# A change to a kernel

A Trainium2 kernel in raw Bass. Each change is traced through the code before it is run; then its result is given, and at the end why.

## The inputs

From the reference program:

~~~python
D_MODEL = 1024
BATCH = 1
SEQ = 128
DEPTH = 2
DEC_BATCH = 1
DEC_SEQ = 128
PAST_LEN = 128
F32 = jnp.float32
GRID_W = 64
HEAD_DIM = 64
HEADS_PER_GROUP = D_MODEL // (4 * HEAD_DIM)
MIX_WIDTH = 4 * HEADS_PER_GROUP * HEAD_DIM
WIN_HEADS = HEADS_PER_GROUP
WIN_KV_HEADS = WIN_HEADS // 2
WINDOW = 128
BLOCK = 128
DIFF_HEADS = HEADS_PER_GROUP
DIFF_HALF = HEAD_DIM // 2
MLA_HEADS = HEADS_PER_GROUP
MLA_Q_RANK = 3 * D_MODEL // 16
MLA_KV_RANK = D_MODEL // 8
MLA_NOPE = HEAD_DIM
MLA_ROPE = HEAD_DIM // 2
MLA_VDIM = HEAD_DIM
NA_HEADS = HEADS_PER_GROUP
NA_ROWS = 8
NA_COLS = 16
D_FF = ((8 * D_MODEL // 3 + 127) // 128) * 128
N_EXPERTS = 8
TOP_K = 2
D_FF_EXPERT = 7 * D_MODEL // 2
ROPE_THETA = 10000.0
EPS = 1e-6
NEG_INF = -1e30
DENSE_KEY_LIMIT = 2048
Q_BLOCK = 128
IN_WIDTH = sum(IN_SIZES)
kernel_name = 'hybrid_diffusion_parallel_heads_step'
~~~

The reference program's inputs, by name, type and shape:

~~~text
x_prompt: float32 [1, 128, 1024]
x_sample: float32 [1, 128, 1024]
cache_win_k: float32 [1, 2, 2, 128, 64]
cache_win_v: float32 [1, 2, 2, 128, 64]
cache_diff_k: float32 [1, 2, 4, 128, 64]
cache_diff_v: float32 [1, 2, 4, 128, 64]
cache_mla_ckv: float32 [1, 2, 128, 128]
cache_mla_kpe: float32 [1, 2, 128, 32]
cache_na_k: float32 [1, 2, 4, 128, 64]
cache_na_v: float32 [1, 2, 4, 128, 64]
c: float32 [1, 1024]
c_ctx: float32 [1024]
w_ada: float32 [2, 1024, 6144]
b_ada: float32 [2, 6144]
norm_mix_pre: float32 [2, 1024]
norm_mix_post: float32 [2, 1024]
norm_ffn_pre: float32 [2, 1024]
norm_ffn_post: float32 [2, 1024]
w_in: float32 [2, 1024, 2400]
w_o: float32 [2, 1024, 1024]
win_sink: float32 [2, 4]
diff_lq1: float32 [2, 32]
diff_lk1: float32 [2, 32]
diff_lq2: float32 [2, 32]
diff_lk2: float32 [2, 32]
diff_subln: float32 [2, 64]
mla_q_norm: float32 [2, 192]
mla_kv_norm: float32 [2, 128]
mla_wuq: float32 [2, 192, 384]
mla_wukv: float32 [2, 128, 512]
na_rpb: float32 [2, 4, 15, 31]
ffn_w_gate: float32 [1, 1024, 2816]
ffn_w_up: float32 [1, 1024, 2816]
ffn_w_down: float32 [1, 2816, 1024]
moe_router: float32 [1, 1024, 8]
moe_w_gate: float32 [1, 8, 1024, 3584]
moe_w_up: float32 [1, 8, 1024, 3584]
moe_w_down: float32 [1, 8, 3584, 1024]
~~~

## The kernel

This version passes the check below. Parts that the changes do not touch are left out, as marked.

~~~python
import math
from contextlib import ExitStack
import numpy as np
import concourse.bass as bass
from concourse import mybir
F32 = mybir.dt.float32
F32R = mybir.dt.float32r
I32 = mybir.dt.int32
ALU = mybir.AluOpType
ACT = mybir.ActivationFunctionType
AX = mybir.AxisListType.X
P = 128
D = 1024
KT = D // P
DEPTH = 2
EPS = 1e-6
GRID_W = 64
HD = 64
NA_COLS = 16
RPB_R, RPB_C = 15, 31
IN_W = 2400
FF = 2816
# ... lines 23 to 29 stand in the diff
WIN_N = 480
NWIN = IN_W // WIN_N
NFF = FF // 256
NJ = FE // 512
# ... lines 34 to 36 left out
C_COS64, C_SIN64, C_COS32, C_SIN32, C_REV8, C_NEGH, C_SEL = 768, 832, 896, 928, 960, 968, 970
C_N = C_SEL + 2
# ... lines 39 to 48 left out
def constants():
# ... lines 50 to 60 left out
    for width, cc, sc in ((64, C_COS64, C_SIN64), (32, C_COS32, C_SIN32)):
# ... lines 62 to 67 left out
            c[:, sc + o:sc + o + h] = np.concatenate([-np.sin(ang), np.sin(ang)], 1)
    c[:, C_REV8:C_REV8 + 8] = 8 - np.arange(8)
    for s in range(2):
# ... lines 71 to 85 stand in the diff
    return FFN_U + 3 * NFF if which else wo_u(l, 1) + 2
def bcast_row(src, l, n, parts=P):
    return bass.AP(tensor=src.tensor, offset=l * n, ap=[[0, parts], [1, n]])
def program(nc, ins, outs):
    (x_prompt, x_sample, cwk, cwv, cdk, cdv, cckv, ckpe, cnk, cnv, c_lat, c_ctx, w_ada, b_ada,
     n_mix_pre, n_mix_post, n_ffn_pre, n_ffn_post, w_in, w_o, win_sink, lq1, lk1, lq2, lk2, subln,
     q_norm, kv_norm, wuq_d, wukv_d, rpb, fwg, fwu, fwd, router, mwg, mwu, mwd, consts) = ins
    (y_prompt, y_sample, nwk, nwv, ndk, ndv, nckv, nkpe, nnk, nnv) = outs
    with ExitStack() as ctx:
        def sb(name, shape, dt=F32):
            return ctx.enter_context(nc.sbuf_tensor(name, shape, dt))
        def sem(name):
            return ctx.enter_context(nc.semaphore(name))
        raw = sb("raw", [P, NRAW, UNIT])
        w_hi = sb("w_hi", [P, NSPL, UNIT], F32R)
        w_lo = sb("w_lo", [P, NSPL, UNIT], F32R)
        cst = sb("cst", [P, C_N])
        x = sb("x", [P, 2, D])
# ... lines 104 to 111 stand in the diff
        gcol = sb("gcol", [P, 4, DEPTH, KT])
        stat = sb("stat", [P, 144])
        par = sb("par", [P, R_N])
        small = sb("small", [P, 256])
        otmp = sb("otmp", [P, 256])
# ... lines 117 to 156 left out
        rows_g = region[0:64, 9256:9384]
        rows_b = region[0:96, 9384:9512]
# ... lines 159 to 162 left out
        ps = ctx.enter_context(nc.psum_tensor("ps", [P, 8, 512], F32))
        def ident(n=P):
            return cst[0:n, C_ID:C_ID + n]
        def h_of(l, which):
            return hT if which else hTn
        raw_in = [sem(f"raw_in{i}") for i in range(NRAW)]
        hi_done, lo_done, hi_used, used = sem("hi_done"), sem("lo_done"), sem("unit_hi_used"), sem("unit_used")
        in_cst, in_c, in_g = sem("in_cst"), sem("in_c"), sem("in_g")
        in_x = [sem("in_x0"), sem("in_x1")]
        in_rtr = sem("in_rtr")
# ... lines 173 to 179 stand in the diff
        csq, crs = sem("c_sq"), sem("c_rstd")
        cnorm = sem("c_norm")
        m_done = sem("moe_done")
        qr_ready = sem("qr_ready")
        prep_mm = [sem("prep_mm0"), sem("prep_mm1")]
        prep_evac = [sem("prep_evac0"), sem("prep_evac1")]
        scores, sm_bias, probs_ready, pT, pt_evac, o_mm, o_evac = (sem(n) for n in ("scores", "softmax_bias", "probs_ready", "probs_T", "probs_T_evac", "o_mm", "o_evac"))
        sink_d, sink_e = sem("sink_arg"), sem("sink_exp")
        lam_s, lam_e = sem("lam_sums"), sem("lam_exp")
        dsq, drs, o_ready, oT, o_hi, o_lo = (sem(n) for n in ("diff_sq", "diff_rstd", "o_ready", "o_T", "o_hi", "o_lo"))
        psq, prs, gb, gbs, x_upd = (sem(n) for n in ("post_sq", "post_rstd", "gate_bcast", "gate_bcast_sbuf", "x_updated"))
        f_sil, f_h, f_T, f_hi, f_lo = (sem(n) for n in ("ffn_silu", "ffn_h", "ffn_hT", "ffn_h_hi", "ffn_h_lo"))
        r_mm, r_rowT, r_row, r_diff, r_exp, r_pos, r_ready = (sem(n) for n in ("rt_logits", "rt_rows", "rt_rows_evac", "rt_diff", "rt_exp", "rt_pos", "rt_ready"))
        m_pick, m_gath, m_xhi, m_xlo, m_pw, m_bT, m_back = (sem(n) for n in ("moe_pick", "moe_gather", "moe_x_hi", "moe_x_lo", "moe_pick_w", "moe_back_T", "moe_back"))
        m_sil, m_h, m_T, m_hi, m_lo = (sem(n) for n in ("moe_silu", "moe_h", "moe_hT", "moe_h_hi", "moe_h_lo"))
        m_y0, m_y1, m_c, m_acc = (sem(n) for n in ("moe_y_half0", "moe_y_half1", "moe_comb", "moe_acc"))
        out_ctx = [sem("out_ctx0"), sem("out_ctx1")]
        out_x = sem("out_x")
# ... lines 198 to 205 stand in the diff
            return P * (1 + s)
        def prep_copies(s, step, b):
            nk, k = nk_of(s), keys[s]
            def halves(i, src):
# ... lines 210 to 234 left out
        def proj_copies(s, j):
            src = ps[:, 2 + 2 * (j % 2) + s, :]
# ... lines 237 to 239 left out
            return [(proj[s][:, 0:256].rearrange("p (r g d) -> p r g d", r=2, g=2),
                     src[:, 0:256].rearrange("p (g r d) -> p r g d", r=2, g=2)),
                    (proj[s][:, 256:WIN_N], src[:, 256:WIN_N])]
        def score_view(s):
            if s == 0:
# ... lines 245 to 251 stand in the diff
            return w_lo[:, c % NSPL, n]
# ... lines 253 to 319 stand in the diff
            with sp.If(n > CAP):
                moe_pass(1)
            for s, y in ((0, y_prompt), (1, y_sample)):
                sp.wait_ge(x_upd, 7 + s)
                sp.dma_start(y[0], x[:, s, :]).then_inc(out_x, 16)
            sp.wait_ge(out_x, 32)
            for l in range(DEPTH):
                sp.wait_ge(out_ctx[l], NOUT)
        @block.gpsimd
        def _(pool):
            steps = [0]
            def link(i):
                steps[0] += 1
                i.then_inc(pool_step, 1)
                pool.wait_ge(pool_step, steps[0])
            pool.dma_start(rows_c[0:8, :], c_ctx.rearrange("(k n) -> k n", k=KT)).then_inc(in_c, 16)
            pool.dma_start(rows_c[8:16, :], c_lat[0].rearrange("(k n) -> k n", k=KT)).then_inc(in_c, 16)
            pool.dma_start(cst[:, :], consts).then_inc(in_cst, 16)
            pool.dma_start(x[:, 0, :], x_prompt[0]).then_inc(in_x[0], 16)
            pool.dma_start(x[:, 1, :], x_sample[0]).then_inc(in_x[1], 16)
            for i, v in enumerate((n_mix_pre, n_mix_post, n_ffn_pre, n_ffn_post)):
                pool.dma_start(rows_g[16 * i:16 * i + 16, :], v.rearrange("l (k n) -> (l k) n", k=KT)).then_inc(in_g, 16)
            pool.dma_start(rows_b, b_ada.rearrange("l (k n) -> (l k) n", n=P)).then_inc(in_g, 16)
# ... lines 343 to 360 left out
            def layer_loads(l):
# ... lines 362 to 374 left out
                for i in range(2):
                    src = wuq_d[l, 96 * i:96 * i + 96, :].rearrange("p (h d) -> p h d", h=4)
# ... lines 377 to 379 left out
                src = wukv_d[l].rearrange("p (h d) -> p h d", h=4)
# ... lines 381 to 385 left out
                for qr in range(2):
                    for kr in range(2):
                        first = (l * 4 * RPB_R + kr - qr + 7) * RPB_C - (GRID_W - 1) + NA_COLS - 1
# ... lines 389 to 391 left out
            def context_outputs(l):
                pool.wait_ge(win_evac[0], NWIN * (l + 1))
# ... lines 394 to 399 left out
            for l in range(DEPTH):
# ... lines 401 to 406 left out
                for s in range(2):
# ... lines 408 to 412 left out
                    pool.tensor_tensor(stat[:, o + 4:o + 6], stat[:, o + 2:o + 4],
                                       cst[:, C_NEGH:C_NEGH + 1].to_broadcast([P, 2]), ALU.pow).then_inc(crs, 1)
# ... lines 415 to 427 left out
            post(1, 1)
        @block.scalar
# ... lines 430 to 441 stand in the diff
                split[0] = max(split[0], end)
            steps = [0]
            def link(i):
                steps[0] += 1
                i.then_inc(act_step, 1)
# ... lines 447 to 458 stand in the diff
                    if q < 2:
                        act.wait_ge(in_x[s], 16)
# ... lines 461 to 463 left out
                for s in range(2):
                    q = 4 * l + 2 * which + s
                    act.wait_ge(nrs, q + 1)
                    act.activation(xn[:, s, :], x[:, s, :], ACT.Copy, scale=stat[:, 3 * q + 2:3 * q + 3]).then_inc(nxn, 1)
            def norm_hi(l, which):
                for s in range(2):
                    act.wait_ge(nh, 4 * l + 2 * which + s + 1)
                    act.activation(x_hi[:, s, :], h_of(l, which)[s], ACT.Copy).then_inc(nhi, 1)
# ... lines 472 to 478 left out
            def exps(l, i):
# ... lines 480 to 483 left out
                for h in range(4):
                    src = probs[:, s, h, 0:nk] if biased else score_view(s)[:, h, :]
# ... lines 486 to 491 left out
            def post_sq(l, which):
                for s in range(2):
                    q = 4 * l + 2 * which + s
                    if q < 6:
                        act.wait_ge(used, y_end(l, which))
                        src, dst = ps[:, 2 + 2 * s:4 + 2 * s, :], junk.rearrange("p (a b) -> p a b", a=2)
                    else:
                        src, dst = acc[s], junk
# ... lines 500 to 506 left out
            def ffn():
# ... lines 508 to 535 left out
            def moe(p):
# ... lines 537 to 543 left out
                def y_half(e):
                    act.wait_ge(used, 42 * e + (b + 42))
                    act.activation(y_sb[:, 0:512], ps[:, 2, :], ACT.Copy).then_inc(m_y0, 1)
                def expert(e, first):
                    n0 = 7 * e + 56 * p
                    hi(7 * e, b)
                    hi(7 * e, b + 1)
                    if not first:
                        y_half(e - 1)
                    for k in range(2, 6):
                        hi(7 * e, b + k)
                    silu(42 * e + (b + 4))
                    hi(7 * e, b + 6)
                    act.wait_ge(m_bT, e + (8 * p + 1))
                    if not first:
                        act.wait_ge(m_c, 2 * e + 16 * p)
                    elif p:
                        act.wait_ge(m_c, 16 * p)
                    act.activation(back, ps[:, 1, 0:256].rearrange("p (s c) -> p s c", s=2), ACT.Copy).then_inc(m_back, 1)
                    h_round(n0)
                    for k in range(3, 6):
                        hi(7 * e, b + 4 + k)
                    silu(42 * e + (b + 8))
                    with act.Fori(2, NJ) as j:
                        for k in range(3):
                            hi(7 * e + (j - 1), b + 4 + k)
                        h_round(n0 + j - 1)
                        for k in range(3, 6):
                            hi(7 * e + (j - 1), b + 4 + k)
                        silu(42 * e + 6 * j + (b + 2))
                    hi(7 * e, b + 40)
                    hi(7 * e, b + 41)
                    h_round(n0 + (NJ - 1))
                    gathered_hi(e + (9 * p + 1))
                gathered_hi(9 * p)
                expert(0, True)
                with act.Fori(1, NE) as e:
# ... lines 581 to 592 stand in the diff
                    act.wait_ge(out_ctx[l - 1], NOUT)
                for j in range(NWIN):
                    split_to(win_u(l, j) + 3)
                    act.wait_ge(used, win_end(l, j))
                    for dst, src in proj_copies(0, j):
                        last = act.activation(dst, src, ACT.Copy)
                    last.then_inc(win_evac[0], 1)
                act.wait_ge(win_evac[0], NWIN * (l + 1))
                for s in range(2):
                    if s:
                        act.wait_ge(win_evac[1], NWIN * (l + 1))
# ... lines 604 to 607 left out
                    if s == 0:
                        act.activation(kp4[0].rearrange("p (h d) -> p h d", h=4),
                                       proj[0][:, KPE:KPE + 32].unsqueeze(1).to_broadcast([P, 4, 32]), ACT.Copy).then_inc(kp4_ready[0], 1)
                act.wait_ge(lam_s, l + 1)
# ... lines 612 to 651 stand in the diff
            n = act.value_load(flag[0:1, 0:1], min_val=0, max_val=2 * P)
            with act.If(n > CAP):
# ... lines 654 to 659 left out
        def _(dve):
            steps, split = [0], [0]
            def link(i):
                steps[0] += 1
                i.then_inc(dve_step, 1)
                dve.wait_ge(dve_step, steps[0])
            def lo(t, c):
                dve.wait_ge(hi_done, 6 * t + (c + 1))
# ... lines 668 to 695 stand in the diff
                    link(dve.tensor_tensor(mtmp[:, :, :], src, b2(bcol[:, l, k, :], 2), ALU.add))
# ... lines 697 to 703 stand in the diff
                    dve.tensor_tensor(gdiag(4 * l + 2 * which + s).rearrange("p (k n) -> p k n", k=KT),
                                      cst[:, C_ID:C_ID + P].unsqueeze(1).to_broadcast([P, KT, P]), b2(g, P),
                                      ALU.mult).then_inc(diag_ready, 1)
# ... lines 707 to 719 stand in the diff
                    dve.wait_ge(nhi, 4 * l + 2 * which + s + 1)
                    dve.tensor_sub(x_lo[:, s, :], h_of(l, which)[s], x_hi[:, s, :]).then_inc(nlo, 1)
# ... lines 722 to 735 left out
            def prep(l, k):
# ... lines 737 to 740 left out
                if step == "BM":
                    mask = cst[:, C_MASK:C_MASK + P].unsqueeze(1).to_broadcast([P, 4, P])
                    dve.tensor_tensor(bm.rearrange("p (h k) -> p h k", h=4), ps[:, b, :].rearrange("p (h k) -> p h k", h=4),
                                      mask, ALU.add).then_inc(prep_evac[1], 1)
# ... lines 745 to 763 left out
            def soft_pre(l, i):
# ... lines 765 to 768 left out
                mx, nb = sm[:, s, 0:4], sm[:, s, 4:8]
# ... lines 770 to 827 left out
            def ffn():
# ... lines 829 to 901 left out
            def moe(p):
# ... lines 903 to 917 left out
                def expert(e, first):
                    n0 = 7 * e + 56 * p
                    lo(7 * e, b)
                    lo(7 * e, b + 1)
                    if not first:
                        y_half(e - 1)
                    for k in range(2, 5):
                        lo(7 * e, b + k)
                    if not first:
                        accumulate(e - 1)
                    lo(7 * e, b + 5)
                    hidden(n0)
                    lo(7 * e, b + 6)
                    lo(7 * e, b + 7)
                    h_rest(n0)
                    dve.wait_ge(m_bT, e + (8 * p + 1))
                    dve.wait_ge(m_gath, e + (9 * p + 1))
                    picks(p, e + 1)
                    lo(7 * e + 1, b + 2)
                    lo(7 * e + 1, b + 3)
                    hidden(n0 + 1)
                    with dve.Fori(2, NJ) as j:
                        for k in range(3):
                            lo(7 * e + (j - 1), b + 4 + k)
                        h_rest(n0 + j - 1)
                        for k in range(3, 6):
                            lo(7 * e + (j - 1), b + 4 + k)
                        hidden(n0 + j)
                    lo(7 * e, b + 40)
                    lo(7 * e, b + 41)
                    h_rest(n0 + (NJ - 1))
                    gathered_lo(e + (9 * p + 1))
                picks(p, 0)
                gathered_lo(9 * p)
                expert(0, True)
                with dve.Fori(1, NE) as e:
                    expert(e, False)
                y_half(NE - 1)
                accumulate(NE - 1)
# ... lines 957 to 969 stand in the diff
                    for dst, src in proj_copies(1, j):
                        last = dve.tensor_copy(dst, src)
                    last.then_inc(win_evac[1], 1)
                dve.wait_ge(win_evac[1], NWIN * (l + 1))
# ... lines 974 to 992 left out
                for i in range(2):
                    o = R_LAM + 64 * i
                    last = dve.tensor_tensor_reduce(out=xn[:, 1, 512 + 32 * i:544 + 32 * i], in0=par[:, o:o + 32], in1=par[:, o + 32:o + 64],
                                                    scale=1.0, scalar=0.0, op0=ALU.mult, op1=ALU.add, accum_out=lam[:, i:i + 1])
                last.then_inc(lam_s, 1)
                dve.wait_ge(lam_e, l + 1)
                link(dve.scalar_tensor_tensor(out=lam[:, 4:5], in0=lam[:, 3:4], scalar=-lam_init, in1=lam[:, 2:3],
                                              op0=ALU.add, op1=ALU.subtract))
# ... lines 1001 to 1020 stand in the diff
                    o4 = xn[:, s, 256:512].rearrange("p (h d) -> p h d", h=4)
                    st = 80 + 12 * n
                    link(dve.tensor_tensor(o4, o4, b2(stat[:, st:st + 4], HD), ALU.mult))
                    dve.tensor_tensor(o4, o4, par[:, R_SUB:R_SUB + 64].unsqueeze(1).to_broadcast([P, 4, HD]),
                                      ALU.mult).then_inc(o_ready, 1)
                for s in range(2):
                    dve.wait_ge(o_hi, 2 * l + s + 1)
# ... lines 1028 to 1037 stand in the diff
                    ffn()
                    residual(0, 1)
            route()
# ... lines 1041 to 1049 left out
        def _(pe):
            def products(t, c, tiles):
                pe.wait_ge(hi_done, 6 * t + (c + 1))
# ... lines 1053 to 1055 left out
                last.then_inc(hi_used, 1)
                pe.wait_ge(lo_done, 6 * t + (c + 1))
                for out, xh, xl, w, start, stop in tiles:
                    last = pe.matmul(out, xh, split_lo(c, w), start=False, stop=stop, skip_group_check=True)
                last.then_inc(used, 1)
            def xcols(s, k):
                return x_hi[:, s, P * k:P * k + P], x_lo[:, s, P * k:P * k + P]
            pe.wait_ge(in_cst, 16)
# ... lines 1064 to 1088 stand in the diff
                for s in range(2):
                    q = 4 * l + 2 * which + s
                    if q >= 2:
                        pe.wait_ge(gbs, q - q % 2)
                    pe.wait_ge(nxn, q + 1)
                    for k in range(KT):
                        last = pe.transpose(ps[:, 2 * s + k // 4, cols(k % 4, P)], xn[:, s, cols(k, P)], ident())
                    last.then_inc(nT, 1)
            def gates(l, which, s):
                q = 4 * l + 2 * which + s
                pe.wait_ge(diag_ready, q + 1)
# ... lines 1100 to 1104 left out
            def prep(l, k):
                for s in range(2):
# ... lines 1107 to 1112 left out
                    elif k == 0:
                        pe.wait_ge(win_evac[s], NWIN * (l + 1))
# ... lines 1115 to 1218 left out
            def attention(l):
                for k in range(np_(1)):
# ... lines 1221 to 1237 stand in the diff
                    if s == 0:
                        pe.wait_ge(pt_evac, 10 * (l + 1))
                    else:
                        pe.wait_ge(o_evac, 10 * (l + 1))
# ... lines 1242 to 1247 stand in the diff
                for j in range(2):
                    for h in range(2):
                        tiles = [(ps[:, 2 + 2 * s + j, :], *xcols(s, 4 * h + k), cols(k, 512), h == 0 and k == 0, h == 1 and k == 3)
# ... lines 1251 to 1308 left out
            def moe(p):
# ... lines 1310 to 1342 left out
                def expert(e, first):
                    n0 = 7 * e + 56 * p
                    pe.wait_ge(m_xhi, e + (9 * p + 1))
                    pe.wait_ge(m_xlo, e + (9 * p + 1))
                    pe.wait_ge(m_sil, n0 + 1)
                    gate_up(7 * e, b, 0)
                    pe.wait_ge(m_h, n0 + 1)
                    gate_up(7 * e, b + 2, 1)
                    if not first:
                        combine(e - 1)
                    for t in range(2):
                        last = pe.transpose(ps[:, 1, cols(t, P)], pickw[:, t, :], ident())
                    last.then_inc(m_bT, 1)
                    pe.wait_ge(m_sil, n0 + 2)
                    gate_up(7 * e, b + 4, 0)
                    hidden_T(n0)
                    gate_up(7 * e + 1, b, 1)
                    if not first:
                        pe.wait_ge(m_acc, 2 * e + 16 * p)
                    elif p:
                        pe.wait_ge(m_acc, 16 * p)
                    down(7 * e + 1, b + 2, n0, first=True)
                    with pe.Fori(2, NJ) as j:
                        pe.wait_ge(m_sil, n0 + j + 1)
                        gate_up(7 * e + (j - 1), b + 4, 0)
                        hidden_T(n0 + j - 1)
                        gate_up(7 * e + j, b, 1)
                        down(7 * e + j, b + 2, n0 + j - 1)
                    hidden_T(n0 + (NJ - 1))
                    gather(e + 1)
                    down(7 * e, b + 40, n0 + (NJ - 1), final=True)
# ... lines 1374 to 1378 left out
                expert(0, True)
                with pe.Fori(1, NE) as e:
# ... lines 1381 to 1403 stand in the diff
                for j in range(NWIN):
                    if j >= 2:
                        for s in range(2):
                            pe.wait_ge(win_evac[s], NWIN * l + j - 1)
# ... lines 1408 to 1413 left out
                ada(l, 20)
                ada(l, 21)
# ... lines 1416 to 1422 stand in the diff
                    pe.wait_ge(f_lo, NFF)
                    pe.wait_ge(f_h, NFF)
# ... lines 1425 to 1453 left out
~~~

## The check

Each version is built for the chip and then run in the instruction-level simulator with its race detector on. The run must end, and the outputs must be finite and agree with the reference within bounds. A version can fail by a data race, a semaphore race, a deadlock, NaN or inf, wrong values, a read of memory that it has not written, or a refusal by the build. The simulator fills memory that was never written with NaN and refuses most reads of bytes that still belong to an earlier tile.

## Change 1, to the kernel above

~~~diff
--- before.py
+++ after.py
@@ -23,7 +23,6 @@
 NE = 8
 FE = 3584
 QR = 192
-CM = 72
 UNIT = 2048
 NRAW = 6
 NSPL = 2
@@ -71,15 +70,41 @@
         c[s, C_SEL + s] = c[s + 2, C_SEL + s] = 1.0
     c[:, C_NEGH] = -0.5
     return c
-BASE = [0, 38 + 3 * NFF]
-FFN_U = BASE[0] + 38
-MOE_U = BASE[1] + 38
-def ada_u(l, c):
-    return BASE[l] + 2 * c + (0 if c < 4 else 2 * NWIN if c < 10 else 2 * NWIN + 4)
+def stream():
+    units = []
+    for l in range(DEPTH):
+        if l == 0:
+            units += [("ada", 0, n) for n in (4, 5, 6, 7, 0, 1, 2, 3)]
+            units += [("win", 0, n) for n in range(2 * NWIN)]
+        else:
+            units += [("win", 1, 0), ("win", 1, 1)]
+            units += [("ada", 1, n) for n in (4, 5, 6, 7, 0, 1, 2, 3)]
+            units += [("win", 1, n) for n in range(2, 2 * NWIN)]
+        units += [("ada", l, n) for n in range(8, 15)]
+        units += [("wo", l, 0), ("wo", l, 1)]
+        units += [("ada", l, n) for n in range(15, 20)]
+        units += [("wo", l, 2), ("wo", l, 3)]
+        units += [("ada", l, n) for n in range(20, 24)]
+        if l == 0:
+            units += [("ffn", 0, n) for n in range(3 * NFF)]
+    return units
+STREAM = stream()
+ADA = [u for u in STREAM if u[0] == "ada"]
+SPLIT = [u for u in STREAM if u[0] != "ada"]
+AT = {u: r for r, u in enumerate(STREAM)}
+FFN_R, FFN_U = AT["ffn", 0, 0], SPLIT.index(("ffn", 0, 0))
+MOE_R, MOE_U = len(STREAM), len(SPLIT)
+SECTIONS = [(l, k) for l in range(DEPTH) for k in (1, 0, 2, 3, 4, 5)]
+def raw_of(c):
+    return AT[SPLIT[c]] if c < MOE_U else c - MOE_U + MOE_R
+def ada_end(l, n):
+    return ADA.index(("ada", l, n)) + 1
+def section_end(l, k):
+    return max(ada_end(l, 4 * k + i) for i in range(4))
 def win_u(l, j):
-    return BASE[l] + 8 + 2 * j
+    return SPLIT.index(("win", l, 0)) + 2 * j
 def wo_u(l, j):
-    return BASE[l] + 20 + 2 * NWIN + 2 * j
+    return SPLIT.index(("wo", l, 0)) + 2 * j
 def win_end(l, j):
     return win_u(l, j) + 2
 def y_end(l, which):
@@ -104,8 +129,7 @@
         xn = sb("xn", [P, 2, D])
         x_hi = sb("x_hi", [P, 2, D], F32R)
         x_lo = sb("x_lo", [P, 2, D], F32R)
-        cond = sb("cond", [P, KT, CM], F32R)
-        mrow = sb("mrow", [4, D])
+        cond = sb("cond", [P, KT, 2])
         mod = sb("mod", [P, DEPTH, 6, KT, 2])
         mtmp = sb("mtmp", [P, KT, 2])
         bcol = sb("bcol", [P, DEPTH, 6, KT])
@@ -173,7 +197,7 @@
         in_layer = [sem("in_layer0"), sem("in_layer1")]
         cond_T, cond_ready = sem("cond_T"), sem("cond_ready")
         qz_zero, cond_silu, init_T, init_cols = sem("qz_zero"), sem("cond_silu"), sem("init_T"), sem("init_cols")
-        row_evac, col_mm, mod_ready, diag_ready = sem("row_evac"), sem("col_mm"), sem("mod_ready"), sem("gate_diag_ready")
+        ada_used, mod_ready, diag_ready = sem("ada_unit_used"), sem("mod_ready"), sem("gate_diag_ready")
         nsq, nrs, nxn, nT, nh, nhi, nlo = (sem(n) for n in ("norm_sq", "norm_rstd", "norm_rows", "norm_T", "norm_h", "norm_hi", "norm_lo"))
         win_evac = [sem("win_evac0"), sem("win_evac1")]
         roped, kp4_ready = sem("roped"), [sem("kp4_ready0"), sem("kp4_ready1")]
@@ -198,8 +222,8 @@
         pool_step, act_step, dve_step = sem("pool_step"), sem("act_step"), sem("dve_step")
         NOUT = 8 * 16
         N_LAYER = (6 + 2 + 6 + 8 + 4) * 16
-        def ada_ps(k):
-            return ps[:, 6, 64 + 16 * k:80 + 16 * k]
+        def ada_ps(l, k):
+            return ps[:, 6 + SECTIONS.index((l, k)) % 2, 0:16]
         def np_(s):
             return len(PREP[s])
         def nk_of(s):
@@ -245,7 +269,7 @@
                 return ps[:, 2, :].rearrange("p (h k) -> p h k", h=4)
             return ps[:, 4:6, :].rearrange("p a (b k) -> p (a b) k", b=2)
         def width(u):
-            return 4 * WIN_N if any(win_u(l, 0) <= u < win_u(l, NWIN) for l in range(DEPTH)) else UNIT
+            return 4 * WIN_N if u < MOE_U and SPLIT[u][0] == "win" else UNIT
         def split_hi(c, n):
             return w_hi[:, c % NSPL, n]
         def split_lo(c, n):
@@ -253,67 +277,112 @@
         block = ctx.enter_context(nc.Block())
         @block.sync
         def _(sp):
-            def load(u, slot, dst, src):
-                if not (isinstance(u, int) and u < NRAW):
-                    sp.wait_ge(lo_done, u - NRAW + 1)
+            def slot_free(r):
+                if r < NRAW:
+                    return
+                before = STREAM[r - NRAW] if r - NRAW < MOE_R else None
+                if before is None:
+                    sp.wait_ge(lo_done, r - NRAW - MOE_R + MOE_U + 1)
+                elif before[0] == "ada":
+                    sp.wait_ge(ada_used, ada_end(*before[1:]))
+                else:
+                    sp.wait_ge(lo_done, SPLIT.index(before) + 1)
+            def fetch(slot, dst, src):
                 sp.dma_start(dst, src).then_inc(raw_in[slot], 16)
-            def load_k(u, src, rows0, cols, col0=0):
-                dst = raw[:, u % NRAW, 0:4 * cols].rearrange("p (k n) -> p k n", k=4)
-                load(u, u % NRAW, dst, src[rows0:rows0 + 512, col0:col0 + cols].rearrange("(k p) n -> p k n", p=P))
-            def ada(l, c):
-                for h in range(2):
-                    load_k(ada_u(l, c) + h, w_ada[l], 512 * h, 512, 512 * c)
-            for l in range(DEPTH):
-                for c in range(4):
-                    ada(l, c)
-                for j in range(NWIN):
-                    for h in range(2):
-                        load_k(win_u(l, j) + h, w_in[l], 512 * h, WIN_N, WIN_N * j)
-                for c in range(4, 10):
-                    ada(l, c)
-                for j in range(2):
-                    for h in range(2):
-                        load_k(wo_u(l, j) + h, w_o[l], 512 * h, 512, 512 * j)
-                for c in range(10, 12):
-                    ada(l, c)
-                if l == 0:
-                    def ffn_gu(u, slot, w, f):
-                        load(u, slot, raw[:, slot, :].rearrange("p (k n) -> p k n", k=KT),
-                             w[0, :, bass.ds(256 * f, 256)].rearrange("(k p) n -> p k n", p=P))
-                    def ffn_d(u, slot, f):
-                        load(u, slot, raw[:, slot, :].rearrange("p (t n) -> p t n", t=2),
-                             fwd[0, bass.ds(256 * f, 256), :].rearrange("(t p) n -> p t n", p=P))
-                    ffn_gu(FFN_U, FFN_U % NRAW, fwg, 0)
-                    ffn_gu(FFN_U + 1, (FFN_U + 1) % NRAW, fwu, 0)
-                    with sp.Fori(0, (NFF - 1) // 2) as i:
-                        for k in range(2):
-                            u, s0 = 6 * i + (FFN_U + 2 + 3 * k), FFN_U + 2 + 3 * k
-                            ffn_gu(u, s0 % NRAW, fwg, 2 * i + (k + 1))
-                            ffn_gu(u + 1, (s0 + 1) % NRAW, fwu, 2 * i + (k + 1))
-                            ffn_d(u + 2, (s0 + 2) % NRAW, 2 * i + k)
-                    ffn_d(FFN_U + 3 * NFF - 1, (FFN_U + 3 * NFF - 1) % NRAW, NFF - 1)
-            def moe_gu(u, slot, w, e, j, h):
-                load(u, slot, raw[:, slot, :].rearrange("p (k n) -> p k n", k=4),
-                     w[0, bass.ds(e, 1), 512 * h:512 * h + 512, bass.ds(512 * j, 512)]
-                     .rearrange("a (k p) n -> p (a k) n", p=P))
-            def moe_d(u, slot, e, j, h):
-                load(u, slot, raw[:, slot, :].rearrange("p (t n) -> p t n", t=2),
-                     mwd[0, bass.ds(e, 1), bass.ds(512 * j + 256 * h, 256), :]
-                     .rearrange("a (t p) n -> p (a t) n", p=P))
+            def rows4(r, src, rows0, cols, col0):
+                slot_free(r)
+                fetch(r % NRAW, raw[:, r % NRAW, 0:4 * cols].rearrange("p (k n) -> p k n", k=4),
+                      src[rows0:rows0 + 512, col0:col0 + cols].rearrange("(k p) n -> p k n", p=P))
+            def ffn_gu(slot, w, f):
+                fetch(slot, raw[:, slot, :].rearrange("p (k n) -> p k n", k=KT),
+                      w[0, :, bass.ds(256 * f, 256)].rearrange("(k p) n -> p k n", p=P))
+            def ffn_d(slot, f):
+                fetch(slot, raw[:, slot, :].rearrange("p (t n) -> p t n", t=2),
+                      fwd[0, bass.ds(256 * f, 256), :].rearrange("(t p) n -> p t n", p=P))
+            def ffn_unit(n):
+                slot_free(FFN_R + n)
+                slot, f, k = (FFN_R + n) % NRAW, (n + 1) // 3, (n + 1) % 3
+                if n < 2:
+                    ffn_gu(slot, (fwg, fwu)[n], 0)
+                elif n == 3 * NFF - 1:
+                    ffn_d(slot, NFF - 1)
+                elif k < 2:
+                    ffn_gu(slot, (fwg, fwu)[k], f)
+                else:
+                    ffn_d(slot, f - 1)
+            for r, (what, l, n) in enumerate(STREAM[:FFN_R]):
+                if what == "ada":
+                    rows4(r, w_ada[l], 512 * (n % 2), 512, 512 * (n // 2))
+                elif what == "win":
+                    rows4(r, w_in[l], 512 * (n % 2), WIN_N, WIN_N * (n // 2))
+                else:
+                    rows4(r, w_o[l], 512 * (n % 2), 512, 512 * (n // 2))
+            for n in range(8):
+                ffn_unit(n)
+            with sp.Fori(1, (NFF - 1) // 2) as i:
+                for k in range(2):
+                    for q in range(3):
+                        n = 2 + 3 * k + q
+                        sp.wait_ge(lo_done, 6 * i + (FFN_U + n - NRAW + 1))
+                        slot = (FFN_R + n) % NRAW
+                        if q < 2:
+                            ffn_gu(slot, (fwg, fwu)[q], 2 * i + (k + 1))
+                        else:
+                            ffn_d(slot, 2 * i + k)
+            ffn_unit(3 * NFF - 1)
+            for r, (what, l, n) in list(enumerate(STREAM))[FFN_R + 3 * NFF:]:
+                if what == "ada":
+                    rows4(r, w_ada[l], 512 * (n % 2), 512, 512 * (n // 2))
+                elif what == "win":
+                    rows4(r, w_in[l], 512 * (n % 2), WIN_N, WIN_N * (n // 2))
+                else:
+                    rows4(r, w_o[l], 512 * (n % 2), 512, 512 * (n // 2))
+            def moe_gu(slot, w, e, j, h):
+                fetch(slot, raw[:, slot, :].rearrange("p (k n) -> p k n", k=4),
+                      w[0, bass.ds(e, 1), 512 * h:512 * h + 512, bass.ds(512 * j, 512)]
+                      .rearrange("a (k p) n -> p (a k) n", p=P))
+            def moe_d(slot, e, j, h):
+                fetch(slot, raw[:, slot, :].rearrange("p (t n) -> p t n", t=2),
+                      mwd[0, bass.ds(e, 1), bass.ds(512 * j + 256 * h, 256), :]
+                      .rearrange("a (t p) n -> p (a t) n", p=P))
             def moe_pass(p):
                 b = MOE_U + p * 42 * NE
-                with sp.Fori(0, NE) as e:
+                def free(t, c):
+                    sp.wait_ge(lo_done, 6 * t + (c - NRAW + 1))
+                def expert(e, first):
                     for k, w in ((0, mwg), (2, mwu)):
                         for h in range(2):
-                            moe_gu(42 * e + (b + k + h), (b + k + h) % NRAW, w, e, 0, h)
-                    with sp.Fori(1, NJ) as j:
+                            if first:
+                                slot_free(raw_of(b + k + h))
+                            else:
+                                free(7 * e, b + k + h)
+                            moe_gu(raw_of(b + k + h) % NRAW, w, e, 0, h)
+                    def block(j, first):
                         for k, w in ((0, mwg), (2, mwu)):
                             for h in range(2):
-                                moe_gu(42 * e + 6 * j + (b - 2 + k + h), (b + 4 + k + h) % NRAW, w, e, j, h)
+                                c = b + 4 + k + h
+                                if first:
+                                    slot_free(raw_of(c))
+                                else:
+                                    free(7 * e + (j - 1), c)
+                                moe_gu(raw_of(c) % NRAW, w, e, j, h)
                         for h in range(2):
-                            moe_d(42 * e + 6 * j + (b + 2 + h), (b + 8 + h) % NRAW, e, j - 1, h)
+                            c = b + 8 + h
+                            if first:
+                                slot_free(raw_of(c))
+                            else:
+                                free(7 * e + (j - 1), c)
+                            moe_d(raw_of(c) % NRAW, e, j - 1, h)
+                    if first:
+                        block(1, True)
+                    with sp.Fori(2 if first else 1, NJ) as j:
+                        block(j, False)
                     for h in range(2):
-                        moe_d(42 * e + (b + 40 + h), (b + 40 + h) % NRAW, e, NJ - 1, h)
+                        free(7 * e, b + 40 + h)
+                        moe_d(raw_of(b + 40 + h) % NRAW, e, NJ - 1, h)
+                expert(0, True)
+                with sp.Fori(1, NE) as e:
+                    expert(e, False)
             moe_pass(0)
             sp.wait_ge(r_ready, 1)
             n = sp.value_load(flag[0:1, 0:1], min_val=0, max_val=2 * P)
@@ -430,12 +499,13 @@
         def _(act):
             split = [0]
             def hi(t, c):
-                act.wait_ge(raw_in[c % NRAW], 16 * t + 16 * (c // NRAW + 1))
+                r = raw_of(c)
+                act.wait_ge(raw_in[r % NRAW], 16 * t + 16 * (r // NRAW + 1))
                 n = c - NSPL + 1
                 if n > 0:
                     act.wait_ge(hi_used, 6 * t + n)
                     act.wait_ge(lo_done, 6 * t + n)
-                act.activation(split_hi(c, slice(0, width(c))), raw[:, c % NRAW, 0:width(c)], ACT.Copy).then_inc(hi_done, 1)
+                act.activation(split_hi(c, slice(0, width(c))), raw[:, r % NRAW, 0:width(c)], ACT.Copy).then_inc(hi_done, 1)
             def split_to(end):
                 for u in range(split[0], end):
                     hi(0, u)
@@ -447,12 +517,6 @@
                 act.wait_ge(act_step, steps[0])
             act.wait_ge(in_c, 32)
             act.activation(rows_s, rows_c, ACT.Silu).then_inc(cond_silu, 1)
-            def rows(l, c):
-                n = 6 * l + c // 2
-                if c % 2 == 0 and n:
-                    act.wait_ge(col_mm, n)
-                act.wait_ge(used, ada_u(l, c) + 2)
-                act.activation(mrow[:, 512 * (c % 2):512 * (c % 2) + 512], ps[0:4, 7, :], ACT.Copy).then_inc(row_evac, 1)
             def norm_rows(l, which):
                 for s in range(2):
                     q = 4 * l + 2 * which + s
@@ -581,12 +645,7 @@
                     expert(e, False)
                 y_half(NE - 1)
             for l in range(DEPTH):
-                if l == 0:
-                    split_to(2)
                 norm_rows(l, 0)
-                for c in range(4):
-                    split_to(ada_u(l, c) + 3)
-                    rows(l, c)
                 split_to(win_u(l, 0) + 2)
                 norm_hi(l, 0)
                 if l:
@@ -612,40 +671,26 @@
                 act.activation(lam[:, 2:4], lam[:, 0:2], ACT.Exp).then_inc(lam_e, 1)
                 for k in range(np_(0)):
                     prep(l, k)
-                    if k in (3, 5, 7):
-                        split_to(ada_u(l, 4) + (k + 1) // 2)
-                    if k == 6:
-                        rows(l, 4)
-                split_to(ada_u(l, 6) + 1)
-                rows(l, 5)
                 for i in range(10):
                     exps(l, i)
-                    if i in (2, 4, 6, 8):
-                        rows(l, 5 + i // 2)
-                    if i < 7:
-                        split_to(ada_u(l, 6) + i + 2)
-                split_to(wo_u(l, 1))
+                    if i in (6, 8):
+                        split_to(wo_u(l, 0) + i // 2 - 2)
                 for s in range(2):
                     act.wait_ge(oT, 2 * l + s + 1)
                     act.activation(x_hi[:, s, :].rearrange("p (a b) -> p a b", a=2), ps[:, 4 * s:4 * s + 2, :],
                                    ACT.Copy).then_inc(o_hi, 1)
                 split_to(wo_u(l, 1) + 1)
                 gate_rows(l, 0, 0)
-                split_to(ada_u(l, 11))
+                split_to(wo_u(l, 2))
                 post_sq(l, 0)
                 gate_rows(l, 0, 1)
-                rows(l, 10)
                 norm_rows(l, 1)
-                split_to(ada_u(l, 12))
                 if l == 0:
                     norm_hi(l, 1)
-                rows(l, 11)
-                if l == 0:
                     ffn()
                     post_sq(0, 1)
                     gate_rows(0, 1, 0)
                     gate_rows(0, 1, 1)
-                    split_to(ada_u(1, 1))
             route()
             moe(0)
             act.wait_ge(r_ready, 1)
@@ -668,28 +713,26 @@
                 if c >= NSPL:
                     dve.wait_ge(used, 6 * t + (c - NSPL + 1))
                 n = slice(0, width(c))
-                dve.tensor_sub(split_lo(c, n), raw[:, c % NRAW, n], split_hi(c, n)).then_inc(lo_done, 1)
+                dve.tensor_sub(split_lo(c, n), raw[:, raw_of(c) % NRAW, n], split_hi(c, n)).then_inc(lo_done, 1)
             def split_to(end):
                 for u in range(split[0], end):
                     lo(0, u)
                 split[0] = max(split[0], end)
             def b2(v, n):
                 return v.unsqueeze(2).to_broadcast([P, v.shape[1], n])
-            dve.memset(cond[:, :, :].bitcast(F32), 0.0).then_inc(cond_ready, 1)
-            dve.wait_ge(cond_ready, 1)
             dve.wait_ge(cond_T, 1)
-            cT = ps[:, 6, 0:16].rearrange("p (s k) -> p k s", s=2)
-            link(dve.tensor_copy(cond[:, :, 0:2], cT))
-            dve.tensor_sub(cond[:, :, 2:4], cT, cond[:, :, 0:2]).then_inc(cond_ready, 1)
+            dve.tensor_copy(cond[:, :, :], ps[:, 6, 0:16].rearrange("p (s k) -> p k s", s=2)).then_inc(cond_ready, 1)
             def init_columns():
                 dve.wait_ge(init_T, 1)
-                dve.tensor_copy(gcol[:, :, :, :], ps[:, 6, 256:320].rearrange("p (a l k) -> p a l k", a=4, l=DEPTH))
-                dve.tensor_copy(bcol[:, :, :, :], ps[:, 6, 384:480].rearrange("p (l a k) -> p l a k", l=DEPTH, a=6)).then_inc(init_cols, 1)
+                dve.tensor_copy(gcol[:, :, :, :], ps[:, 5, 0:64].rearrange("p (a l k) -> p a l k", a=4, l=DEPTH))
+                dve.tensor_copy(bcol[:, :, :, :], ps[:, 5, 128:224].rearrange("p (l a k) -> p l a k", l=DEPTH, a=6)).then_inc(init_cols, 1)
                 dve.wait_ge(init_cols, 1)
+            sections = [0]
             def section(l, k):
-                n = 6 * l + k
-                dve.wait_ge(col_mm, n + 1)
-                src = ada_ps(k).rearrange("p (k s) -> p k s", s=2)
+                sections[0] += 1
+                assert SECTIONS[sections[0] - 1] == (l, k)
+                dve.wait_ge(ada_used, section_end(l, k))
+                src = ada_ps(l, k).rearrange("p (k s) -> p k s", s=2)
                 if k % 3 == 0:
                     dve.tensor_tensor(mod[:, l, k, :, :], src, b2(bcol[:, l, k, :], 2), ALU.add).then_inc(mod_ready, 1)
                 else:
@@ -697,7 +740,7 @@
                     g = gcol[:, {1: 0, 2: 1, 4: 2, 5: 3}[k], l, :]
                     dve.scalar_tensor_tensor(out=mod[:, l, k, :, :], in0=mtmp[:, :, :], scalar=1.0 if k % 3 == 1 else 0.0,
                                              in1=b2(g, 2), op0=ALU.add, op1=ALU.mult).then_inc(mod_ready, 1)
-                dve.wait_ge(mod_ready, n + 1)
+                dve.wait_ge(mod_ready, sections[0])
             def diagonals(l, which):
                 for s in range(2):
                     g = mod[:, l, 3 * which + 2, :, s]
@@ -707,13 +750,17 @@
             def norm_cols(l, which):
                 if which:
                     dve.wait_ge(out_ctx[l], NOUT)
+                h = [h_of(l, which)[s].rearrange("p (k t) -> p k t", k=KT) for s in range(2)]
                 for s in range(2):
                     q = 4 * l + 2 * which + s
-                    h = h_of(l, which)[s].rearrange("p (k t) -> p k t", k=KT)
                     dve.wait_ge(nT, q + 1)
-                    link(dve.tensor_tensor(h, ps[:, 2 * s:2 * s + 2, :].rearrange("p a (b t) -> p (a b) t", t=P),
-                                           b2(mod[:, l, 3 * which + 1, :, s], P), ALU.mult))
-                    dve.tensor_tensor(h, h, b2(mod[:, l, 3 * which, :, s], P), ALU.add).then_inc(nh, 1)
+                    last = dve.tensor_tensor(h[s], ps[:, 2 * s:2 * s + 2, :].rearrange("p a (b t) -> p (a b) t", t=P),
+                                             b2(mod[:, l, 3 * which + 1, :, s], P), ALU.mult)
+                link(last)
+                if not which:
+                    section(l, 0)
+                for s in range(2):
+                    dve.tensor_tensor(h[s], h[s], b2(mod[:, l, 3 * which, :, s], P), ALU.add).then_inc(nh, 1)
                 if (l, which) == (1, 1):
                     return
                 for s in range(2):
@@ -957,13 +1004,12 @@
             for l in range(DEPTH):
                 lam_init = 0.8 - 0.6 * math.exp(-0.3 * l)
                 if l == 0:
-                    split_to(ada_u(0, 2))
                     init_columns()
-                split_to(ada_u(l, 2) + 2)
-                section(l, 0)
-                split_to(win_u(l, 0) + 2)
+                else:
+                    split_to(win_u(l, 0) + 2)
                 section(l, 1)
                 norm_cols(l, 0)
+                split_to(win_u(l, 0) + 2)
                 for j in range(NWIN):
                     split_to(win_u(l, j) + 3)
                     dve.wait_ge(used, win_end(l, j))
@@ -1001,20 +1047,17 @@
                 link(dve.tensor_scalar(par[:, R_SUB:R_SUB + 64], par[:, R_SUB:R_SUB + 64], 1.0 - lam_init, None, ALU.mult))
                 for k in range(np_(1)):
                     prep(l, k)
-                    if k in (3, 5, 7, 9):
-                        split_to(ada_u(l, 4) + (k + 1) // 2)
                 section(l, 2)
                 soft_pre(l, 0)
                 for i in range(10):
                     if i + 1 < 10:
                         soft_pre(l, i + 1)
                     soft_T(l, i)
-                    if i < 7:
-                        split_to(ada_u(l, 6) + i + 2)
-                    if i in (4, 8):
-                        section(l, 2 + i // 4)
+                    if i in (6, 8):
+                        split_to(wo_u(l, 0) + i // 2 - 2)
+                    if i == 8:
+                        section(l, 3)
                     soft_out(l, i)
-                split_to(wo_u(l, 1))
                 for s in range(2):
                     n = 2 * l + s
                     dve.wait_ge(drs, n + 1)
@@ -1028,10 +1071,10 @@
                     dve.tensor_sub(x_lo[:, s, :].rearrange("p (a b) -> p a b", a=2), ps[:, 4 * s:4 * s + 2, :],
                                    x_hi[:, s, :].rearrange("p (a b) -> p a b", a=2)).then_inc(o_lo, 1)
                 diagonals(l, 0)
-                split_to(ada_u(l, 11))
+                split_to(wo_u(l, 2))
+                section(l, 4)
                 residual(l, 0)
                 norm_cols(l, 1)
-                split_to(ada_u(l, 12))
                 section(l, 5)
                 if l == 0:
                     diagonals(0, 1)
@@ -1064,25 +1107,18 @@
             pe.wait_ge(cond_silu, 1)
             pe.transpose(ps[:, 6, 0:16], rows_s, ident(16)).then_inc(cond_T, 1)
             def ada(l, n):
-                c, h = n // 2, n % 2
-                u, s = ada_u(l, c) + h, (ada_u(l, c) + h) % NSPL
-                if h == 0 and (l or c):
-                    pe.wait_ge(row_evac, 12 * l + c)
-                for part, ready in ((w_hi, hi_done), (w_lo, lo_done)):
-                    pe.wait_ge(ready, u + 1)
+                r, c, h = AT["ada", l, n], n // 2, n % 2
+                slot, seq = r % NRAW, SECTIONS.index((l, c // 2))
+                if n % 4 == 0 and seq >= 2:
+                    pe.wait_ge(mod_ready, seq - 1)
+                pe.wait_ge(raw_in[slot], 16 * (r // NRAW + 1))
+                for nb in range(4):
+                    o = 8 * (c % 2) + 2 * nb
                     for kt in range(4):
-                        last = pe.matmul(ps[0:CM, 7, :], cond[:, 4 * h + kt, :], part[:, s, 512 * kt:512 * kt + 512],
-                                         start=h == 0 and kt == 0 and part is w_hi, stop=h == 1 and kt == 3 and part is w_lo)
-                    last.then_inc(hi_used if part is w_hi else used, 1)
-            def columns(l, k):
-                n = 6 * l + k
-                pe.wait_ge(row_evac, 2 * n + 2)
-                if n:
-                    pe.wait_ge(mod_ready, n)
-                for kt in range(KT):
-                    last = pe.matmul(ada_ps(k)[:, 2 * kt:2 * kt + 2], mrow[0:4, P * kt:P * kt + P], cst[0:4, C_SEL:C_SEL + 2],
-                                     start=True, stop=True)
-                last.then_inc(col_mm, 1)
+                        last = pe.matmul(ada_ps(l, c // 2)[:, o:o + 2], raw[:, slot, 512 * kt + P * nb:512 * kt + P * nb + P],
+                                         cond[:, 4 * h + kt, :], start=h == 0 and kt == 0, stop=h == 1 and kt == 3,
+                                         skip_group_check=True)
+                last.then_inc(ada_used, 1)
             def cols(k, n):
                 return slice(n * k, n * k + n)
             def norm_T(l, which):
@@ -1221,17 +1257,16 @@
                     prep(l, k)
                     if k in (3, 5, 7, 9):
                         ada(l, 8 + (k - 3) // 2)
-                columns(l, 2)
                 item_scores(l, 0)
                 for i in range(10):
                     if i + 1 < 10:
                         item_scores(l, i + 1)
                     item_T(l, i)
-                    if i in (4, 8):
-                        columns(l, 2 + i // 4)
-                    if i < 8:
-                        ada(l, 12 + i)
+                    if i % 2 == 0:
+                        ada(l, 12 + i // 2)
                     item_out(l, i)
+                ada(l, 17)
+                ada(l, 18)
             def out_projection(l):
                 for s in range(2):
                     pe.wait_ge(o_ready, 2 * l + s + 1)
@@ -1242,6 +1277,7 @@
                     for k in range(KT):
                         last = pe.transpose(ps[:, 4 * s + k // 4, cols(k % 4, P)], xn[:, s, cols(k, P)], ident())
                     last.then_inc(oT, 1)
+                ada(l, 19)
                 pe.wait_ge(o_evac, 10 * (l + 1))
                 pe.wait_ge(o_hi, 2 * l + 2)
                 pe.wait_ge(o_lo, 2 * l + 2)
@@ -1381,23 +1417,25 @@
                     expert(e, False)
                 combine(NE - 1)
             for l in range(DEPTH):
-                if l:
+                if l == 0:
+                    pe.wait_ge(cond_ready, 1)
+                    for n in (4, 5, 6, 7):
+                        ada(0, n)
+                    pe.wait_ge(in_g, 80)
+                    pe.transpose(ps[:, 5, 0:64], rows_g, ident(64))
+                    pe.transpose(ps[:, 5, 128:224], rows_b, ident(96)).then_inc(init_T, 1)
+                    ada(0, 0)
+                    norm_T(0, 0)
+                    for n in (1, 2, 3):
+                        ada(0, n)
+                else:
                     gates(0, 1, 0)
                     gates(0, 1, 1)
-                if l == 0:
-                    pe.wait_ge(cond_ready, 2)
-                for n in range(8):
-                    ada(l, n)
-                    if n == 3 and l == 0:
-                        pe.wait_ge(in_g, 80)
-                        pe.transpose(ps[:, 6, 256:320], rows_g, ident(64))
-                        pe.transpose(ps[:, 6, 384:480], rows_b, ident(96)).then_inc(init_T, 1)
-                    if n == 4:
-                        if l == 0:
-                            pe.wait_ge(init_cols, 1)
-                        columns(l, 0)
-                norm_T(l, 0)
-                columns(l, 1)
+                    for n in (4, 5, 6, 7, 0):
+                        ada(1, n)
+                    norm_T(1, 0)
+                    for n in (1, 2, 3):
+                        ada(1, n)
                 for s in range(2):
                     pe.wait_ge(nhi, 4 * l + s + 1)
                     pe.wait_ge(nlo, 4 * l + s + 1)
@@ -1416,7 +1454,6 @@
                 norm_T(l, 1)
                 ada(l, 22)
                 ada(l, 23)
-                columns(l, 5)
                 if l == 0:
                     pe.wait_ge(mod_ready, 6)
                     dense()
~~~

### Trace

**Step 1. The hunks in order.**
- Constants: `CM` goes. `stream()` lists raw loads; `SPLIT` numbers only the units that are split hi/lo. `raw_of`, `ada_end` and `section_end` are new.
- Buffers: `cond` becomes fp32 [P, 8, 2]; `mrow` goes.
- Semaphores: `ada_used` replaces `row_evac` and `col_mm`.
- `ada_ps(l, k)` is 16 columns of bank 6 or 7, alternating by section.
- SP: `slot_free`, `fetch`, and unrolled first trips of the FFN and MoE loads.
- ACT: `hi` uses `raw_of`; `rows` goes; split points move.
- DVE: one copy makes `cond`; init columns read bank 5; `section` waits on `ada_used`; `norm_cols` takes section 0 between multiply and add.
- PE: `ada` multiplies raw fp32 weights directly into `ada_ps`; `columns` goes; calls are reordered.

**Step 2. Numbering.** NWIN is 5, NFF is 11. Per layer there are 24 ada, 10 win and 4 wo units. `SPLIT` gives `wo_u(0,0)` = 10 and `FFN_U` = 14; `FFN_R` = 38. MOE_R − MOE_U = 48 ada units, a multiple of 6, and an expert's 42 units are a multiple of 6, so slots stay constant in the loops. `hi` waits for `16 * t + 16 * (r // NRAW + 1)`; six split units per t are six consecutive raw units inside the FFN and MoE. The count holds.

**Step 3. FFN loads.** `for n in range(8)` covers 0 to 7. The loop runs i = 1..4 and covers 8 to 31, then `ffn_unit(32)`. At i = 1, n = 2 the unit is 8; the wait is FFN_U + 6 + 2 − 6 + 1 = FFN_U + 3, which is unit 2's lo. Closed.

**Step 4. MoE loads.** For c = b + 6 in the first block, r − 6 = MOE_R, so `before` is None and the wait is MOE_U + 1: unit 0 of the MoE. For c = b + 4 it is an ada unit, waited on through `ada_used`. At j = 2, c = b + 4: `free(7 * e + 1, c)` waits b + 4 + 6 − 6 + 1, the unit six back. Nothing is wrong here.

**Step 5. Does raw-slot order deadlock PE against SP?** PE's ada order in layer 0 is 4–7, 0, 1, 2, 3; 8–11 in prep; 12–16 at i = 0, 2, 4, 6, 8; 17, 18; 19; 20–23. That is the stream order. ada 16 reuses the slot of ada 12; ada 19 reuses that of wo 0, whose split is at `if i in (6, 8)`: i = 6 gives `wo_u + 1`, i = 8 gives `wo_u + 2`. DVE performs these without waiting on ada 19. In layer 1, ada 0 reuses the slot of win(1,0), whose lo is done by DVE's `else: split_to(win_u(l, 0) + 2)` before section 1, and whose hi ACT does after `norm_rows(1, 0)`, which needs no later ada. No cycle appears.

**Step 6. Are the section banks reused safely?** The order is 1, 0, 2, 3, 4, 5. Section seq 2 (n = 8) waits `mod_ready` ≥ 1, the reader of the same bank; seq 4 (n = 16, at i = 8) waits ≥ 3, met by `section(l, 2)` before the softmax items; seq 5 (n = 20) waits ≥ 4, met by `section(l, 3)` in DVE's i = 8. That section needs ada 15, issued at PE's i = 6. Layer 1's n = 4 waits ≥ 5. So a PE write cannot meet the DVE read of the same section bank. `cond_T` in bank 6 is read before `cond_ready`, which PE awaits. Whether omitted attention or gate code uses banks 6 and 7 is in unseen lines.

**Step 7. Init columns in bank 5.** `init_T` is on the second transpose and PE completes matmuls in order. `norm_T` writes banks 0 to 3; the window projections reach bank 5 only after `nhi`/`nlo`, which follow DVE's init reads. Closed by those waits.

**Step 8. `norm_cols`.** Two multiplies, then `link(last)`; both precede the adds. `section(l, 0)` needs ada 0–3, which PE issues after `norm_T` without waiting on `nh`. No hang.

**Step 9. Operands of the new matmul.** Stationary: 128 fp32 columns of raw, `512 * kt + P * nb`. Moving: `cond[:, 4 * h + kt, :]`, fp32, two columns. Output: [128, 2]. For c odd, o = 8 + 2·nb, i.e. model column tile 4 + nb; the DVE view `(k s)` agrees. `raw_in` is awaited before the read and `ada_used` frees the slot. The indices are right.

**Step 10. Does accumulation survive across the two halves?** Trip for section 1, c = 2, bank 6. n = 4 (h = 0):
- nb = 0: kt = 0 has `start=True`, columns 0:2; kt = 1..3 add.
- nb = 1: kt = 0 again has `start=h == 0 and kt == 0`, columns 2:4, same bank, all four quadrants.

The Trainium skill's PSUM page says a first matmul clears the written bits of the whole 2 KiB bank over the quadrants it writes, not only its own columns. So after nb = 1's start, the bits of columns 0:2 are clear, though the data stay. nb = 2 clears 2:4's bits, nb = 3 clears 4:6's. At the end of n = 4 only columns 6:8 have bits set.

n = 5 (h = 1), all `start=False`: nb = 0, kt = 0 meets a clear bit in columns 0:2 and overwrites the half sum from n = 4; kt = 1..3 then add. The same holds for nb = 1 and 2. Only nb = 3 keeps both halves.

**Step 11. Does anything rescue it?** Four groups are open at once in one bank, each with its own start. That page describes exactly this: the later start makes the earlier group's next matmul overwrite, with no error. `skip_group_check=True` turns off a check rather than changing the flags. There is no memset, and DVE writes would not set the bits. c = 3 repeats it: its first start in columns 8:10 comes after c = 2 finished, so it does no harm to finished data, but nb = 0, 1, 2 of c = 3 lose rows 0–511 too. The last section, n = 20..23, behaves alike.

**Step 12. Size.** Six of every eight 128-column tiles of all shifts, scales and gates lack the contribution of `cond` rows 0–511. These modulate both pre-norms and every residual, so outputs stay finite but differ far beyond rounding. PSUM elements were all written, so NaN is not expected.

**Step 13. Weighing.** Slots, semaphores, bank reuse and loop counts close on the printed lines. The lost half sums occur on every schedule, starting with the first ada section. The forecast is a run that ends with finite, wrong outputs; a bank clash with unseen code on banks 6 and 7 is the lesser possibility.

Verdict before the run: it gives wrong values (chance of passing: 5 in 100).

### Result

The version deadlocked.

~~~text
DeadlockException: Deadlock detected!
simulate(): machine quiescent with 17 timeline(s) still parked — deadlock:
  Core 0: SP waits for PE, PE waits for ACT, ACT waits for SP.
  The program has branches, so an instruction said to be still to come may never run.
  Core 0: SP is stuck at I-95 (DMACopy, kernel.py:291): ada_unit_used (Sem124) is 8 and must be >= 9. PE I-4063 (Matmult, kernel.py:1118) would add 1, but comes 42 instruc
~~~

## Trying a fix

SP needs `ada_unit_used` at 9 and it is 8; the message is cut after PE's instruction count. The wait belongs to raw unit 24 (ada 14), whose slot held unit 18 (ada 8). At j = 4, `split_to(win_u(l, j) + 3)` reaches 11 and takes split unit 10, now wo 0, raw unit 25, which SP has not issued. ACT therefore never raises `win_evac[0]` to 5; PE likely waits for that in prep, ahead of ada 8. Step 5 missed this, and DVE has the same line. The new numbering set it off. A repair must end both window splits at `wo_u(l, 0)`; the later calls at i = 6 and 8 take wo 0 and wo 1. Step 10's lost half sums need mending too: one start per section, in its first matmul.

~~~diff
--- before.py
+++ after.py
@@ -652,5 +652,5 @@
                     act.wait_ge(out_ctx[l - 1], NOUT)
                 for j in range(NWIN):
-                    split_to(win_u(l, j) + 3)
+                    split_to(min(win_u(l, j) + 3, wo_u(l, 0)))
                     act.wait_ge(used, win_end(l, j))
                     for dst, src in proj_copies(0, j):
@@ -1012,5 +1012,5 @@
                 split_to(win_u(l, 0) + 2)
                 for j in range(NWIN):
-                    split_to(win_u(l, j) + 3)
+                    split_to(min(win_u(l, j) + 3, wo_u(l, 0)))
                     dve.wait_ge(used, win_end(l, j))
                     for dst, src in proj_copies(1, j):
@@ -1117,5 +1117,5 @@
                     for kt in range(4):
                         last = pe.matmul(ada_ps(l, c // 2)[:, o:o + 2], raw[:, slot, 512 * kt + P * nb:512 * kt + P * nb + P],
-                                         cond[:, 4 * h + kt, :], start=h == 0 and kt == 0, stop=h == 1 and kt == 3,
+                                         cond[:, 4 * h + kt, :], start=n % 4 == 0 and nb == 0 and kt == 0, stop=h == 1 and kt == 3,
                                          skip_group_check=True)
                 last.then_inc(ada_used, 1)
~~~

With the cap, ACT and DVE finish all window evacuations using raw units 8 to 17 only, so prep can issue ada 8 and SP goes on. wo 0 is then split at i = 6, after ada 9 has freed its slot. The single start clears the bank once; each other column tile overwrites on first touch and then adds. The risk is unseen code on banks 6 and 7, in attention or in the router, now that sections alternate between them. Chance of passing: 68 in 100.

The patched version passed the check.

The run confirms that the caps and the single start pass together; neither was run alone, and the patched version was not run on a chip. The patch cures both faults and keeps the change. It gives up splitting unit 10 ahead of the last window evacuation. The forecast's "raw units 8 to 17 only" holds for layer 0; layer 1's window units are 71, 72 and 81 to 88.

## Why change 1 failed

The rule comes from the code: a look-ahead split placed before a queue's own increment may name only units whose load does not depend on that increment. Before the change the same `+ 3` named the first half of `ada_u(l, 4)`. Its slot had last held a window unit, which DVE's earlier splits free without any work from prep.

A chip would hang too; the Trainium skill's page on hangs names unsatisfiable semaphore waits as a cause.

The trace in hindsight. Step 5 went wrong. It placed wo 0's split at `if i in (6, 8)` and concluded "No cycle appears". That assumed that the first request for the unit was the visible new one. Step 2 had already worked out `wo_u(0,0)` = 10, but the unchanged look-ahead was never run at its last trip.

Steps 10 and 11 name a second fault that the Trainium skill's PSUM page supports. The deadlock stopped the run before any output was compared, so no run showed the wrong values. The lost half sums come earlier than the stop, since ada 4 to 7 and 0 to 3 had executed. The patched version starts only in a section's first matmul. Step 13's ranking fell with step 5. Step 8 misplaces one unit: PE issues ada 0 before `norm_T` and only ada 1 to 3 after it; its conclusion, that section 0 does not hang, is not affected.

To carry over. When a change drops, adds or reorders units in a numbered stream, run every unchanged look-ahead such as `+ 3` at its last trip: find which unit the index now names, and whether its load waits, directly or through another queue, on work that comes later in the queue that makes the split.
